# A change to a kernel

A Trainium2 kernel in Tile. Each change is traced through the code before it is run; then its result is given, and at the end why.

## The inputs

From the reference program:

~~~python
D_MODEL = 1024
BATCH = 1
SEQ = 256
DEPTH = 2
GRID_W = 64
Q_BLOCK = 128
HEAD_DIM = 64
ROPE_THETA = 10000.0
RMS_EPS = 1e-6
LN_EPS = 1e-5
A_HEADS = 4
A_KV_HEADS = 2
B_HEADS = 4
NA_WIN_H = 8
NA_WIN_W = 16
C_HEADS = 4
C_NOPE = 64
C_ROPE = 32
C_V = 64
C_Q_RANK = 192
C_KV_RANK = 128
D_CH = 256
CONV_W = 31
N_BRANCH = 4
MIX_W = 256
D_FF = 2816
N_EXPERTS = 8
TOP_K = 2
D_FF_EXPERT = 3584
ALPHA = (2 * DEPTH) ** 0.25
BETA = (8 * DEPTH) ** -0.25
D_IN = ((A_HEADS + 2 * A_KV_HEADS) * HEAD_DIM + 3 * B_HEADS * HEAD_DIM
        + C_Q_RANK + C_KV_RANK + C_ROPE + 2 * D_CH + N_BRANCH * D_MODEL)
kernel_name = 'hybrid_gated_encoder_block'
~~~

The reference program's inputs, by name, type and shape:

~~~text
x: float32 [1, 256, 1024]
ln_in_g: float32 [1024]
ln_in_b: float32 [1024]
w_in: float32 [2, 1024, 6240]
a_q_norm: float32 [2, 64]
a_k_norm: float32 [2, 64]
b_rpb: float32 [2, 4, 15, 31]
c_q_norm: float32 [2, 192]
c_kv_norm: float32 [2, 128]
c_w_uq: float32 [2, 192, 384]
c_w_ukv: float32 [2, 128, 512]
d_conv_w: float32 [2, 31, 1, 256]
d_conv_b: float32 [2, 256]
d_ln_g: float32 [2, 256]
d_ln_b: float32 [2, 256]
w_branch: float32 [2, 4, 256, 1024]
w_out: float32 [2, 1024, 1024]
ln_mix_g: float32 [2, 1024]
ln_mix_b: float32 [2, 1024]
ffn_w1: float32 [1, 1024, 2816]
ffn_w3: float32 [1, 1024, 2816]
ffn_w2: float32 [1, 2816, 1024]
moe_router: float32 [1, 1024, 8]
moe_w1: float32 [1, 8, 1024, 3584]
moe_w3: float32 [1, 8, 1024, 3584]
moe_w2: float32 [1, 8, 3584, 1024]
ln_ffn_g: float32 [2, 1024]
ln_ffn_b: float32 [2, 1024]
~~~

## The kernel

This version passes the check below.

~~~python
import math
from contextlib import ExitStack, nullcontext
import numpy as np
import concourse.bass as bass
import concourse.tile as tile
from concourse import mybir
from concourse.bass import ds
from concourse.masks import make_identity
F32 = mybir.dt.float32
F32R = mybir.dt.float32r
BF16 = mybir.dt.bfloat16
I32 = mybir.dt.int32
U32 = mybir.dt.uint32
AF = mybir.ActivationFunctionType
ALU = mybir.AluOpType
AX = mybir.AxisListType
PSUM = bass.MemoryType.PSUM
D = 1024
S = 256
DEPTH = 2
GRID_W = 64
FF = 2816
NE = 8
FFE = 3584
NU = 42
ALPHA = (2 * DEPTH) ** 0.25
LN_EPS = 1e-5
RMS_EPS = 1e-6
CONV = 31
PAD = CONV // 2
CAP = 128
NZ = 5
LAG = 2
AHEAD = 3
SM_G, SM_CQ, SM_CKV, SM_CW, SM_CB, SM_LG, SM_LB, SM_N = 0, 384, 386, 387, 449, 451, 453, 455
K_CA, K_SA, K_CC, K_SC, K_IO, K_N = 0, 128, 256, 320, 384, 512
def _units():
    seq = []
    for l in range(DEPTH):
        for c, n in (("A", 2048), ("Bqk", 2048)):
            seq += [((c, l, u), n) for u in range(2)]
        seq.append((("Bv", l, 0), 2048))
        seq += [(("C", l, u), 1408) for u in range(2)]
        seq += [(("glu", l, u), 2048) for u in range(2)]
        for n in range(4):
            seq += [(("gate", l, n, h, u), 2048) for h in range(2) for u in range(2)]
            seq.append((("branch", l, n), 2048))
        seq += [(("out", l, h, u), 2048) for h in range(2) for u in range(2)]
        if l == 0:
            seq += [(("f1", j, u), 2048) for j in range(FF // 256) for u in range(2)]
            seq += [(("f2", j), 2048) for j in range(FF // 256)]
    place, off = {}, 0
    for k, n in seq:
        place[k] = (off, n)
        off += 128 * n
    return place, off
PLACE, PRE = _units()
def trunk(tc, A, out):
    nc = tc.nc
    ctx = ExitStack()
    pool = lambda name, **kw: ctx.enter_context(tc.tile_pool(name=name, **kw))
    cst = pool("cst", bufs=1)
    rawp = pool("raw", bufs=4)
    wp = pool("w", bufs=3)
    xp = pool("x", bufs=2)
    lnp = pool("ln", bufs=1)
    zp = pool("z", bufs=1)
    small = pool("small", bufs=2)
    mm = pool("mm", bufs=4, space=PSUM)
    sps = pool("sps", bufs=2, space=PSUM)
    trp = pool("trp", bufs=2, space=PSUM)
    def f(ap):
        return ap.bitcast(F32)
    def load_gb(i):
        g = lnp.tile([128, 2 * D], F32, name="gb")
        nc.sync.dma_start(g[0:1], A["lnp"][i:i + 1])
        for c in (slice(0, D), slice(D, 2 * D)):
            nc.gpsimd.partition_broadcast(g[:, c], g[0:1, c])
        g = g.rearrange("p (a d) -> p a d", a=2)
        return g
    x_in = xp.tile([128, 2, D], F32, name="x")
    gb0 = load_gb(0)
    for t in range(2):
        nc.sync.dma_start(x_in[:, t], A["x"][t * 128:(t + 1) * 128, :])
    kc = cst.tile([128, K_N], F32, name="kc")
    ident = cst.tile([128, 128], F32, name="ident")
    make_identity(nc, ident)
    xh = cst.tile([128, 2, 8, 128], F32R, name="xh")
    xl = cst.tile([128, 2, 8, 128], F32R, name="xl")
    nhalf = cst.tile([128, 16], F32, name="nhalf")
    nc.vector.memset(nhalf, -0.5)
    def fetch(src, pool=None, tag="raw", bufs=None, n=2048, parts=1):
        raw = (pool or rawp).tile([128, 2048], F32, name="raw", tag=tag, **({"bufs": bufs} if bufs else {}))
        for i in range(parts):
            c = slice(i * n // parts, (i + 1) * n // parts)
            nc.sync.dma_start(raw[:, c], src[:, c])
        return raw
    def split(raw, n=2048, parts=2, eng=None):
        wh = wp.tile([128, 2048], F32R, name="wh")
        wl = wp.tile([128, 2048], F32R, name="wl")
        for i in range(parts):
            c = slice(i * n // parts, (i + 1) * n // parts)
            hilo(wh[:, c], wl[:, c], raw[:, c], eng)
        return wh, wl
    later, ahead = [], []
    def unit(*key):
        for _ in range(5):
            if later:
                later.pop(0)()
        if ahead:
            ahead.pop(0)()
        off, n = PLACE[key]
        src = A["wpre"]
        return split(fetch(bass.AP(tensor=src.tensor, offset=src.offset + off, ap=[[n, 128], [1, n]]), n=n), n)
    def hilo(hi, lo, src, eng=None):
        nc.scalar.activation(hi, src, AF.Copy)
        (eng or nc.vector).tensor_tensor(lo, src, f(hi), op=ALU.subtract)
    def mm3(ps, ops, start, stop):
        n = len(ops)
        for q, (i, j) in enumerate(((0, 2), (0, 3), (1, 2))):
            for k, o in enumerate(ops):
                nc.tensor.matmul(ps, o[i], o[j], start=start and q == 0 and k == 0, stop=stop and q == 2 and k == n - 1)
    def rsqrt(out, var, scale, eps):
        n = out.shape[-1]
        if scale is None:
            nc.vector.tensor_scalar(out, var, eps, None, op0=ALU.add)
        else:
            nc.vector.tensor_scalar(out, var, scale, eps, op0=ALU.mult, op1=ALU.add)
        nc.gpsimd.tensor_tensor(out, out, nhalf[:, :n], op=ALU.pow)
    def stats(xn):
        st = small.tile([128, 2, 6], F32, name="st")
        for h in range(2):
            nc.vector.bn_stats(st[:, h], xn[:, h * 512:(h + 1) * 512])
        mv = small.tile([128, 2], F32, name="mv")
        nc.vector.bn_aggr(mv, st.rearrange("p a b -> p (a b)"))
        rs = small.tile([128, 1], F32, name="rs")
        rsqrt(rs, mv[:, 1:2], None, LN_EPS)
        return mv[:, 0:1], rs
    def scaled(xn, gb, mean, rs):
        for h in range(2):
            c = slice(h * 512, (h + 1) * 512)
            nc.vector.scalar_tensor_tensor(xn[:, c], xn[:, c], mean, gb[:, 0, c],
                                           op0=ALU.subtract, op1=ALU.mult)
            nc.vector.scalar_tensor_tensor(xn[:, c], xn[:, c], rs, gb[:, 1, c],
                                           op0=ALU.mult, op1=ALU.add)
    def norm(xn, gb):
        scaled(xn, gb, *stats(xn))
    def norm_sums(xn, gb, sums):
        nm = small.tile([128, 2], F32, name="nmean")
        nc.vector.tensor_scalar(nm[:, 0:1], sums[:, 0:1], sums[:, 1:2], -1.0 / D, op0=ALU.add, op1=ALU.mult)
        nc.vector.tensor_scalar(nm[:, 1:2], nm[:, 0:1], 1.0 / 32, None, op0=ALU.mult)
        vs = small.tile([128, 2], F32, name="vs")
        rs = small.tile([128, 1], F32, name="rs")
        half = [slice(h * 512, (h + 1) * 512) for h in range(2)]
        for h in range(2):
            sq = sps.tile([128, 512], F32, name="s")
            nc.scalar.activation(sq, xn[:, half[h]], AF.Square, scale=1.0 / 32, bias=nm[:, 1:2],
                                 accum_out=vs[:, h:h + 1])
        for h in range(2):
            nc.vector.scalar_tensor_tensor(xn[:, half[h]], xn[:, half[h]], nm[:, 0:1], gb[:, 0, half[h]],
                                           op0=ALU.add, op1=ALU.mult)
        nc.vector.tensor_scalar(rs, vs[:, 0:1], vs[:, 1:2], LN_EPS, op0=ALU.add, op1=ALU.add)
        nc.gpsimd.tensor_tensor(rs, rs, nhalf[:, 0:1], op=ALU.pow)
        for h in range(2):
            nc.vector.scalar_tensor_tensor(xn[:, half[h]], xn[:, half[h]], rs, gb[:, 1, half[h]],
                                           op0=ALU.mult, op1=ALU.add)
            yield half[h]
    xn_t = [None]
    def residual_norm(t, x, ps, gb):
        if t == 0:
            xn_t[0] = xp.tile([128, 2, D], F32, name="x")
        xn = xn_t[0][:, t]
        for h in range(2):
            c = slice(h * 512, (h + 1) * 512)
            nc.vector.scalar_tensor_tensor(xn[:, c], x[:, c], ALPHA, ps[h], op0=ALU.mult, op1=ALU.add)
        norm(xn, gb)
        return xn
    def transposed(t, src):
        for j in range(2):
            ps = trp.tile([128, 4, 128], F32, name="tr")
            for i in range(4):
                k = 4 * j + i
                nc.tensor.transpose(ps[:, i], src[:, k * 128:(k + 1) * 128], ident)
            hilo(xh[:, t, 4 * j:4 * j + 4], xl[:, t, 4 * j:4 * j + 4], ps)
    def gemm_tok(keys, n, by_tile=False):
        ps = [mm.tile([128, 512], F32, name="mm") for _ in range(2)]
        per = 8 // len(keys)
        todo = []
        for u, key in enumerate(keys):
            w = unit(*key)
            todo += [(t, u, w) for t in range(2)]
            if not by_tile:
                part(todo, ps, per, n)
                todo = []
        part(sorted(todo, key=lambda a: a[0]), ps, per, n)
        return ps
    def part(todo, ps, per, n):
        for t, u, (wh, wl) in todo:
            ops = []
            for i in range(per):
                k = u * per + i
                w = slice(i * n, (i + 1) * n)
                ops.append((xh[:, t, k], xl[:, t, k], wh[:, w], wl[:, w]))
            mm3(ps[t][:, :n], ops, u == 0, (u + 1) * per == 8)
    def gemm_feat(keys):
        ps = [mm.tile([128, 2, 128], F32, name="mm") for _ in range(4)]
        for u, key in enumerate(keys):
            wh, wl = unit(*key)
            for b in range(4):
                ops = []
                for i in range(4):
                    k = u * 4 + i
                    w = slice(i * 512 + b * 128, i * 512 + (b + 1) * 128)
                    ops.append((wh[:, w], wl[:, w], xh[:, :, k], xl[:, :, k]))
                mm3(ps[b], ops, u == 0, u == 1)
        return [p.rearrange("p t c -> p (t c)") for p in ps]
    def rope(dst, src, tmp, cos, sin, n):
        h = n // 2
        heads = src.shape[1]
        b = [128, heads, n]
        nc.vector.tensor_tensor(tmp, src, cos[:, None, :].to_broadcast(b), op=ALU.mult)
        bh = [128, heads, h]
        nc.vector.tensor_tensor(dst[:, :, 0:h], src[:, :, h:n], sin[:, None, 0:h].to_broadcast(bh), op=ALU.mult)
        nc.vector.tensor_tensor(dst[:, :, h:n], src[:, :, 0:h], sin[:, None, h:n].to_broadcast(bh), op=ALU.mult)
        nc.vector.tensor_tensor(dst, dst, tmp, op=ALU.add)
    def blocks(*shapes):
        key = f"z{len(zs) % NZ}"
        z, off, out = zp.tile([128, 2048], F32, name="z", tag=key), 0, []
        zs.append(z)
        for p, a, n in shapes:
            out.append(z[:p, off:off + a * n].rearrange("p (a n) -> p a n", a=a))
            off += a * n
        return out
    zs = []
    def attend(pp, heads, qk, v, scale, bias, yh, yl):
        for h in heads:
            q, k = qk(h)
            sc = sps.tile([128, 2, S], F32, name="s")
            for t in range(2):
                nc.tensor.matmul(sc[:, t], q[:, t * 128:(t + 1) * 128], k, start=True, stop=True)
            m = scale
            p, pt = pp[h % 2]
            if bias is not None:
                nc.vector.scalar_tensor_tensor(p, sc, scale, bias(h), op0=ALU.mult, op1=ALU.add)
                sc, m = p, 1.0
            mx = small.tile([128, 2], F32, name="mx")
            nc.vector.tensor_reduce(mx, sc, axis=AX.X, op=ALU.max)
            nm = small.tile([128, 2], F32, name="nm")
            nc.vector.tensor_scalar(nm, mx, -m, None, op0=ALU.mult)
            sm = small.tile([128, 2], F32, name="sm")
            for t in range(2):
                nc.scalar.activation(p[:, t], sc[:, t], AF.Exp, scale=m, bias=nm[:, t:t + 1],
                                     accum_out=sm[:, t:t + 1])
            rc = small.tile([128, 2], F32, name="rc")
            nc.vector.reciprocal(rc, sm)
            for t in range(2):
                nc.vector.tensor_scalar(p[:, t], p[:, t], rc[:, t:t + 1], None, op0=ALU.mult)
            ptp = trp.tile([128, 2, S], F32, name="tr")
            for t in range(2):
                for kt in range(2):
                    nc.tensor.transpose(ptp[:, kt, t * 128:(t + 1) * 128], p[:, t, kt * 128:(kt + 1) * 128], ident)
            nc.scalar.activation(pt, ptp, AF.Copy)
            b = (h % 2) * 64
            yp = trp.tile([128, S], F32, name="tr")
            for kt in range(2):
                nc.tensor.matmul(yp[b:b + 64], v(h, kt), pt[:, kt], start=kt == 0, stop=kt == 1)
            hilo(yh[b:b + 64, h // 2], yl[b:b + 64, h // 2], yp[b:b + 64])
    def mixer(l, xs, gb):
        x = []
        with tc.tile_pool(name=f"mix{l}", bufs=1, reuse_waits="tile") as mp:
            with tc.manual_schedule() if l == 0 else nullcontext():
                pa = [mm.tile([128, 512], F32, name="mm") for _ in range(2)]
                wA = []
                for t in range(2):
                    x.append(xs(t))
                    wA.append(unit("A", l, t))
                    transposed(t, x[t])
                    part([(t, 0, wA[0])], pa, 4, 512)
                part([(0, 1, wA[1]), (1, 1, wA[1])], pa, 4, 512)
            if l == 0:
                nc.sync.dma_start(kc, A["kc"])
            two = (128, 2, S)
            qkA, vA, qkB = blocks((128, 3, S), (128, 2, 128), (128, 4, S))
            vB, p0, p1, pt0 = blocks(two, two, two, two)
            cw, cT = blocks((128, 1, 1280), (128, 3, S))
            cw = cw[:, 0]
            qC, kC = blocks((96, 4, S), (96, 4, S))
            vC, bb, pt1, sq = blocks(two, two, two, (128, 1, 384))
            sq = sq[:, 0]
            pp = ((p0, pt0), (p1, pt1))
            sm = mp.tile([128, SM_N], F32, name="smc")
            nc.sync.dma_start(sm, A["sm"][l])
            gt = gb()
            yT = lambda: (mp.tile([128, 2, S], F32R, name="yh", bufs=3),
                          mp.tile([128, 2, S], F32R, name="yl", bufs=3))
            for t in range(2):
                nc.scalar.activation(sq, pa[t][:, 0:384], AF.Square)
                nc.scalar.activation(vA[:, t], pa[t][:, 384:512], AF.Copy)
                ms = small.tile([128, 6], F32, name="ms")
                nc.vector.tensor_reduce(ms, sq.rearrange("p (h d) -> p h d", d=64), axis=AX.X, op=ALU.add)
                rsqrt(ms, ms, 1.0 / 64, RMS_EPS)
                xg = mp.tile([128, 384], F32, name="tk", bufs=2)
                nc.vector.tensor_tensor(xg, pa[t][:, 0:384], sm[:, SM_G:SM_G + 384], op=ALU.mult)
                xg = xg.rearrange("p (h d) -> p h d", d=64)
                tmp = sq.rearrange("p (h d) -> p h d", d=64)
                qk = mp.tile([128, 384], F32, name="tk", bufs=2)
                qk3 = qk.rearrange("p (h d) -> p h d", d=64)
                rope(qk3, xg, tmp, kc[:, K_CA + t * 64:K_CA + (t + 1) * 64],
                     kc[:, K_SA + t * 64:K_SA + (t + 1) * 64], 64)
                nc.vector.tensor_tensor(qk3, qk3, ms[:, :, None].to_broadcast([128, 6, 64]), op=ALU.mult)
                ps = trp.tile([128, 3, 128], F32, name="tr")
                for i in range(3):
                    nc.tensor.transpose(ps[:, i], qk[:, i * 128:(i + 1) * 128], ident)
                nc.scalar.activation(qkA[:, :, t * 128:(t + 1) * 128], ps, AF.Copy)
            pb = gemm_feat([("Bqk", l, 0), ("Bqk", l, 1)])
            for b in range(4):
                nc.scalar.activation(qkB[:, b], pb[b], AF.Copy)
            pv = gemm_tok([("Bv", l, 0)], 256)
            for t in range(2):
                nc.scalar.activation(vB[:, t], pv[t][:, :S], AF.Copy)
            yA = yT()
            lo64 = lambda h: slice((h // 2) * 64, (h // 2) * 64 + 64)
            attend(pp, range(4), lambda h: (qkA[lo64(h), h % 2], qkA[lo64(h), 2]),
                   lambda h, kt: vA[:, kt, lo64(h)], 0.125, None, *yA)
            nc.sync.dma_start(cw, A["cw"][l])
            pc = gemm_tok([("C", l, 0), ("C", l, 1)], 352)
            ca = mp.tile([128, 2, 352], F32, name="ca", tag="ca")
            for t in range(2):
                nc.scalar.activation(ca[:, t], pc[t][:, :352], AF.Copy)
                rc = small.tile([128, 2], F32, name="rcc")
                nc.vector.scalar_tensor_tensor(sq[:, 0:192], ca[:, t, 0:192], 1.0 / 192, ca[:, t, 0:192],
                                               op0=ALU.mult, op1=ALU.mult, accum_out=rc[:, 0:1])
                nc.vector.scalar_tensor_tensor(sq[:, 192:320], ca[:, t, 192:320], 1.0 / 128, ca[:, t, 192:320],
                                               op0=ALU.mult, op1=ALU.mult, accum_out=rc[:, 1:2])
                rsqrt(rc, rc, None, RMS_EPS)
                nc.vector.tensor_scalar(ca[:, t, 0:192], ca[:, t, 0:192], rc[:, 0:1], None, op0=ALU.mult)
                nc.vector.tensor_scalar(ca[:, t, 192:320], ca[:, t, 192:320], rc[:, 1:2], None, op0=ALU.mult)
                ps = trp.tile([128, 3, 128], F32, name="tr")
                nc.tensor.transpose(ps[:, 0], ca[:, t, 0:128], ident)
                nc.tensor.transpose(ps[0:64, 1], ca[:, t, 128:192], ident)
                nc.tensor.transpose(ps[:, 2], ca[:, t, 192:320], ident)
                tt = slice(t * 128, (t + 1) * 128)
                nc.vector.tensor_scalar(cT[:, 0, tt], ps[:, 0], sm[:, SM_CQ:SM_CQ + 1], None, op0=ALU.mult)
                nc.vector.tensor_scalar(cT[0:64, 1, tt], ps[0:64, 1], sm[0:64, SM_CQ + 1:SM_CQ + 2], None, op0=ALU.mult)
                nc.vector.tensor_scalar(cT[:, 2, tt], ps[:, 2], sm[:, SM_CKV:SM_CKV + 1], None, op0=ALU.mult)
            for t in range(2):
                tt = slice(t * 128, (t + 1) * 128)
                cos = kc[:, K_CC + t * 32:K_CC + (t + 1) * 32]
                sin = kc[:, K_SC + t * 32:K_SC + (t + 1) * 32]
                pq = mm.tile([128, 512], F32, name="mm")
                nc.tensor.matmul(pq[:, :384], cT[:, 0, tt], cw[:, 0:384], start=True, stop=False)
                nc.tensor.matmul(pq[:, :384], cT[0:64, 1, tt], cw[0:64, 384:768], start=False, stop=True)
                pk = mm.tile([128, 512], F32, name="mm")
                nc.tensor.matmul(pk, cT[:, 2, tt], cw[:, 768:1280], start=True, stop=True)
                qf = mp.tile([128, 384], F32, name="tk", bufs=2)
                qf3 = qf.rearrange("p (h d) -> p h d", d=96)
                nc.scalar.activation(qf, pq[:, :384], AF.Copy)
                tmp = sq
                t3 = tmp[:, 0:128].rearrange("p (h d) -> p h d", d=32)
                u3 = tmp[:, 128:256].rearrange("p (h d) -> p h d", d=32)
                rope(u3, qf3[:, :, 64:96], t3, cos, sin, 32)
                nc.vector.tensor_copy(qf3[:, :, 64:96], u3)
                kf = mp.tile([128, 384], F32, name="tk", bufs=2)
                kf3 = kf.rearrange("p (h d) -> p h d", d=96)
                nc.scalar.activation(kf3[:, :, 0:64], pk[:, 0:256].rearrange("p (h d) -> p h d", d=64), AF.Copy)
                nc.scalar.activation(vC[:, t], pk[:, 256:512], AF.Copy)
                k1 = tmp[:, 256:288].rearrange("p (h d) -> p h d", d=32)
                k2 = tmp[:, 288:320].rearrange("p (h d) -> p h d", d=32)
                rope(k2, ca[:, t, 320:352].rearrange("p (h d) -> p h d", d=32), k1, cos, sin, 32)
                nc.vector.tensor_copy(kf3[:, :, 64:96], k2.to_broadcast([128, 4, 32]))
                for dst, src in ((qC, qf), (kC, kf)):
                    ps = trp.tile([128, 4, 128], F32, name="tr")
                    for h in range(4):
                        nc.tensor.transpose(ps[0:96, h], src[:, h * 96:(h + 1) * 96], ident)
                    nc.scalar.activation(dst[:, :, tt], ps[0:96], AF.Copy)
            bt = {}
            def bias(h):
                nc.sync.dma_start(bb, A["biasB"][l, h])
                return bb
            yB = yT()
            hb = lambda h: slice((h % 2) * 64, (h % 2) * 64 + 64)
            attend(pp, range(4), lambda h: (qkB[hb(h), h // 2], qkB[hb(h), 2 + h // 2]),
                   lambda h, kt: vB[:, kt, h * 64:(h + 1) * 64], 0.125, bias, *yB)
            pg = gemm_feat([("glu", l, 0), ("glu", l, 1)])
            ud = mp.tile([128, 2, S + 2 * PAD], F32, name="ud")
            nc.vector.memset(ud, 0.0)
            for c in range(2):
                sg = mp.tile([128, S], F32, name="sg", bufs=2)
                nc.scalar.activation(sg, pg[2 + c], AF.Sigmoid)
                nc.vector.tensor_tensor(ud[:, c, PAD:PAD + S], pg[c], sg, op=ALU.mult)
            ac = mp.tile([128, 2, S], F32, name="ac", tag="ca")
            for c in range(2):
                w = lambda k, c=c: sm[:, SM_CW + c * CONV + k:SM_CW + c * CONV + k + 1]
                later.append(lambda c=c, w=w: nc.vector.tensor_scalar(
                    ac[:, c], ud[:, c, 0:S], w(0), sm[:, SM_CB + c:SM_CB + c + 1], op0=ALU.mult, op1=ALU.add))
                for k in range(1, CONV):
                    later.append(lambda c=c, k=k, w=w: nc.vector.scalar_tensor_tensor(
                        ac[:, c], ud[:, c, k:k + S], w(k), ac[:, c], op0=ALU.mult, op1=ALU.add))
            yC = yD = None
            merged = mp.tile([128, 2, D], F32, name="merged")
            for n in range(4):
                if n == 3:
                    while later:
                        later.pop(0)()
                    yD = yT()
                    dn = mp.tile([128, 2, S], F32, name="dn", tag="ud")
                    for t in range(2):
                        ps = trp.tile([128, S], F32, name="tr")
                        for c in range(2):
                            nc.tensor.transpose(ps[:, c * 128:(c + 1) * 128], ac[:, c, t * 128:(t + 1) * 128], ident)
                        st = small.tile([128, 2, 6], F32, name="st")
                        nc.vector.bn_stats(st[:, 0], ps)
                        mv = small.tile([128, 2], F32, name="mv")
                        nc.vector.bn_aggr(mv, st[:, 0])
                        rs = small.tile([128, 1], F32, name="rs")
                        rsqrt(rs, mv[:, 1:2], None, LN_EPS)
                        nc.vector.tensor_scalar(dn[:, t], ps, mv[:, 0:1], rs, op0=ALU.subtract, op1=ALU.mult)
                    for c in range(2):
                        ps = trp.tile([128, S], F32, name="tr")
                        for t in range(2):
                            nc.tensor.transpose(ps[:, t * 128:(t + 1) * 128], dn[:, t, c * 128:(c + 1) * 128], ident)
                        yd = mp.tile([128, S], F32, name="sg", bufs=2)
                        nc.scalar.activation(yd, ps, AF.Silu, scale=sm[:, SM_LG + c:SM_LG + c + 1],
                                             bias=sm[:, SM_LB + c:SM_LB + c + 1])
                        hilo(yD[0][:, c], yD[1][:, c], yd)
                gate = []
                for h in range(2):
                    pg = gemm_tok([("gate", l, n, h, 0), ("gate", l, n, h, 1)], 512)
                    g = mp.tile([128, 2, 512], F32, name="gate", bufs=3)
                    for t in range(2):
                        nc.scalar.activation(g[:, t], pg[t], AF.Copy)
                    nc.scalar.activation(g, g, AF.Sigmoid)
                    gate.append(g)
                if n == 1:
                    yC = yT()
                    attend(pp, range(4), lambda h: (qC[:, h], kC[:, h]),
                           lambda h, kt: vC[:, kt, h * 64:(h + 1) * 64], 96 ** -0.5, None, *yC)
                    if l == DEPTH - 1:
                        ahead.extend(lambda n=n: moe_raw.append(moe_fetch(n)) for n in range(NZ))
                yh, yl = (yA, yB, yC, yD)[n]
                wh, wl = unit("branch", l, n)
                for t in range(2):
                    for h in range(2):
                        ps = mm.tile([128, 512], F32, name="mm")
                        ops = []
                        for k in range(2):
                            w = slice(k * D + h * 512, k * D + (h + 1) * 512)
                            tt = slice(t * 128, (t + 1) * 128)
                            ops.append((yh[:, k, tt], yl[:, k, tt], wh[:, w], wl[:, w]))
                        mm3(ps, ops, True, True)
                        c = slice(h * 512, (h + 1) * 512)
                        if n == 0:
                            nc.vector.tensor_tensor(merged[:, t, c], ps, gate[h][:, t], op=ALU.mult)
                        else:
                            nc.vector.tensor_tensor(gate[h][:, t], ps, gate[h][:, t], op=ALU.mult)
                            nc.vector.tensor_tensor(merged[:, t, c], merged[:, t, c], gate[h][:, t], op=ALU.add)
                    if n == 3:
                        transposed(t, merged[:, t])
            po = [gemm_tok([("out", l, h, 0), ("out", l, h, 1)], 512, by_tile=h == 1) for h in range(2)]
            return lambda t: residual_norm(t, x[t], [po[0][t], po[1][t]], gt)
    def swiglu(fp, ps):
        s = fp.tile([128, 256], F32, name="fs", bufs=2)
        nc.scalar.activation(s, ps[:, 0:256], AF.Silu)
        nc.vector.tensor_tensor(s, ps[:, 256:512], s, op=ALU.mult)
        return s
    def ffn(xs, gb):
        with tc.tile_pool(name="ffn", bufs=1, reuse_waits="tile") as fp:
            x = []
            for t in range(2):
                x.append(xs(t))
                transposed(t, x[t])
            gt = gb()
            nj = FF // 256
            hh, hl = [], []
            z, = blocks((128, 4, 512))
            for _ in range(NZ - 1):
                zs.append(None)
            for j in range(nj):
                ps = gemm_tok([("f1", j, 0), ("f1", j, 1)], 512)
                tr = trp.tile([128, 2, S], F32, name="tr")
                for t in range(2):
                    s = swiglu(fp, ps[t])
                    for i in range(2):
                        nc.tensor.transpose(tr[:, i, t * 128:(t + 1) * 128], s[:, i * 128:(i + 1) * 128], ident)
                if j < 2:
                    a, b = (z[:, i].bitcast(F32R).rearrange("p (t s) -> p t s", t=2) for i in (2 * j, 2 * j + 1))
                else:
                    a = fp.tile([128, 2, S], F32R, name="hh", bufs=nj - 2)
                    b = fp.tile([128, 2, S], F32R, name="hl", bufs=nj - 2)
                hilo(a, b, tr)
                hh.append(a)
                hl.append(b)
            po = [[mm.tile([128, 512], F32, name="mm") for _ in range(2)] for _ in range(2)]
            def second(j, t, wh, wl):
                tt = slice(t * 128, (t + 1) * 128)
                for h in range(2):
                    ops = []
                    for k in range(2):
                        w = slice(k * D + h * 512, k * D + (h + 1) * 512)
                        ops.append((hh[j][:, k, tt], hl[j][:, k, tt], wh[:, w], wl[:, w]))
                    mm3(po[t][h], ops, j == 0, j == nj - 1)
            for j in range(nj - 2):
                w = unit("f2", j)
                for t in range(2):
                    second(j, t, *w)
            ws = [(j, unit("f2", j)) for j in (nj - 2, nj - 1)]
            for t in range(2):
                for j, w in ws:
                    second(j, t, *w)
            return lambda t: residual_norm(t, x[t], po[t], gt)
    order = []
    for j in range(FFE // 256 + LAG):
        order += [2 * j, 2 * j + 1] * (j < FFE // 256) + [28 + j - LAG] * (j >= LAG)
    moe_raw = []
    def moe_fetch(n):
        return fetch(A["wmoe"][0, order[n]], zp, f"z{n}")
    def moe(xs, gb):
        with tc.tile_pool(name="moe", bufs=1, reuse_waits="tile") as ep:
            nj = FFE // 256
            src = A["wmoe"]
            ready = {}
            count = [0]
            places = [(zp, f"z{n}", None) for n in range(NZ)] + [(rawp, "raw", None)] * 4 + [(ep, "raw2", None)]
            places += [(lnp, "gb", None), (xp, "x", None)]
            ring = len(places)
            def prefetch(i, p, tag, n):
                ready[0, order[i]] = fetch(src[0, order[i]], p, tag, n)
            def block(e, i, inner):
                last = e == NE - 1 and i in order[-2:]
                if inner:
                    raw = fetch(src[e, i], *places[count[0] % NZ])
                    count[0] += 1
                elif (e, i) in ready:
                    raw = ready.pop((e, i))
                else:
                    while places[count[0] % ring][1] == "gb" and (e * NU + order.index(i)) > NE * NU - 36:
                        count[0] += 1
                    raw = fetch(src[e, i], *places[count[0] % ring], parts=2 if last else 1)
                    count[0] += 1
                return split(raw, parts=2 if e == NE - 1 and i in order[-8:] else 1)
            for n in range(NZ, ring - 2):
                prefetch(n, *places[n])
            for n in range(NZ):
                ready[0, order[n]] = moe_raw[n]
            count[0] = ring - 2
            first_parts = []
            def first_split():
                first_parts.append(split(ready.pop((0, order[len(first_parts)])), eng=nc.gpsimd))
            iota = kc[:, K_IO:K_IO + 128]
            rt = ep.tile([128, 8, NE], F32, name="rt")
            nc.sync.dma_start(rt, A["router"])
            tri = ep.tile([128, 2, 128], BF16, name="tri")
            nc.vector.memset(tri, 1.0)
            nc.gpsimd.affine_select(tri[:, 0], tri[:, 0], pattern=[[1, 128]], compare_op=ALU.is_gt, fill=0.0,
                                    base=0, channel_multiplier=-1)
            xT = ep.tile([128, 2, 8, 128], F32, name="rxT", tag="xe")
            sh = [128, 2, NE]
            pos = ep.tile(sh, F32, name="pos")
            selb = ep.tile(sh, BF16, name="selb")
            top = ep.tile(sh, F32, name="top")
            idx = ep.tile([128, 2, 8], U32, name="idx")
            oh2 = ep.tile([128, 2, 2, NE], F32, name="oh2")
            pp = sps.tile([128, 2, NE], F32, name="s")
            x, lps, sel = [], [], []
            flat = lambda a, t: a[:, t].rearrange("p k c -> p (k c)")
            def logits(t, copies):
                lps.append(sps.tile([NE, 128], F32, name="s"))
                for j in range(2):
                    ps = trp.tile([128, 4, 128], F32, name="tr")
                    for i in range(4):
                        k = 4 * j + i
                        nc.tensor.transpose(ps[:, i], x[t][:, k * 128:(k + 1) * 128], ident)
                    copies[j](xT[:, t, 4 * j:4 * j + 4], ps)
                for j in range(2):
                    for k in range(4 * j, 4 * j + 4):
                        nc.tensor.matmul(lps[t], rt[:, k], xT[:, t, k], start=k == 0, stop=k == 7)
            def by_token(t):
                lgT = ep.tile([NE, 128], F32, name="lgT", tag="fs", bufs=2)
                nc.scalar.activation(lgT, lps[t], AF.Copy)
                lp = trp.tile([128, NE], F32, name="tr")
                nc.tensor.transpose(lp, lgT, ident[0:NE, 0:NE])
                lg = ep.tile([128, NE], F32, name="lg", bufs=2)
                nc.scalar.activation(lg, lp, AF.Copy)
                return lg
            def two(t, lg):
                nc.vector.max(top[:, t], lg)
                nc.vector.max_index(idx[:, t], top[:, t], lg)
                sel.append(ep.tile([128, NE], F32, name="sel", bufs=2))
                nc.vector.tensor_tensor(oh2[:, t], iota[:, None, 0:NE].to_broadcast([128, 2, NE]),
                                        idx[:, t, 0:2, None].to_broadcast([128, 2, NE]), op=ALU.is_equal)
                nc.vector.tensor_tensor(selb[:, t], oh2[:, t, 0], oh2[:, t, 1], op=ALU.add)
                if t:
                    nc.tensor.matmul(pp[:, 1], tri[:, 1], selb[:, 0], start=True, stop=False)
                nc.tensor.matmul(pp[:, t], tri[:, 0], selb[:, t], start=t == 0, stop=True)
                nc.vector.tensor_tensor(sel[t], oh2[:, t, 0], oh2[:, t, 1], op=ALU.add)
            def place(t):
                nc.vector.scalar_tensor_tensor(pos[:, t], pp[:, t], 1.0, sel[t], op0=ALU.add, op1=ALU.mult)
                nc.vector.tensor_scalar(pos[:, t], pos[:, t], 1.0, None, op0=ALU.subtract)
            def spin(n):
                ps = mm.tile([128, 512], F32, name="mm")
                for _ in range(n):
                    nc.tensor.matmul(ps[:, 0:256], tri[:, 1], tri.rearrange("p a c -> p (a c)"), start=True, stop=True)
            scopy = lambda dst, src: nc.scalar.activation(dst, src, AF.Copy)
            region = ExitStack()
            region.enter_context(tc.manual_schedule())
            first_split()
            x.append(xs(0))
            first_split()
            x.append(xs(1))
            scopy(flat(xh, 0), x[0])
            logits(0, (scopy, scopy))
            lg0 = by_token(0)
            logits(1, (scopy, nc.vector.tensor_copy))
            nc.vector.tensor_tensor(flat(xl, 0), x[0], f(flat(xh, 0)), op=ALU.subtract)
            hilo(flat(xh, 1), flat(xl, 1), x[1], nc.gpsimd)
            two(0, lg0)
            spin(3)
            place(0)
            first_split()
            lg1 = by_token(1)
            spin(4)
            two(1, lg1)
            spin(4)
            place(1)
            for t in range(2):
                nc.scalar.mul(x[t], x[t], ALPHA)
            gate = ep.tile(sh, F32, name="egate")
            w2 = ep.tile([128, 2], F32, name="rw2")
            w1 = ep.tile([128, 2], F32, name="rw1")
            acc = x
            sums = ep.tile([128, 2, 2], F32, name="sums")
            def weights(*_):
                nc.vector.tensor_scalar(w1, w2, 1.0, None, op0=ALU.add)
                nc.vector.reciprocal(w1, w1)
                nc.vector.tensor_tensor(w2, w2, w1, op=ALU.mult)
                for t in range(2):
                    nc.vector.tensor_scalar(gate[:, t], oh2[:, t, 0], w1[:, t:t + 1], None, op0=ALU.mult)
                    nc.vector.scalar_tensor_tensor(gate[:, t], oh2[:, t, 1], w2[:, t:t + 1], gate[:, t],
                                                   op0=ALU.mult, op1=ALU.add)
            def places_of(e, off):
                oh = ep.tile([128, 2, 256], F32R, name="ohe")
                for t in range(2):
                    for i in range(2):
                        nc.vector.tensor_scalar(oh[:, t, i * 128:(i + 1) * 128], iota, float(off),
                                                pos[:, t, e + i:e + i + 1], op0=ALU.add, op1=ALU.is_equal)
                return oh
            def gather(xe, oh, ks):
                for k in ks:
                    ps = mm.tile([128, 2, 256], F32, name="mm")
                    for b, a in enumerate((xh, xl)):
                        for t in range(2):
                            nc.tensor.matmul(ps[:, b], a[:, t, k], oh[:, t], start=t == 0, stop=t == 1)
                    if k % 2:
                        nc.scalar.activation(xe[:, k], ps, AF.Copy)
                    else:
                        nc.vector.tensor_copy(xe[:, k], ps)
            new_xe = lambda: ep.tile([128, 8, 2, 256], F32R, name="xe")
            class Expert:
                def __init__(self, e, oh, xe, inner=False):
                    self.e, self.oh, self.xe, self.inner = e, oh, xe, inner
                    self.s0 = (e % 2) * 128
                    self.ps, self.s, self.h, self.py = {}, {}, {}, None
                def first(self, j, u, wh, wl):
                    if u == 0:
                        self.ps[j] = mm.tile([128, 512], F32, name="mm")
                    c, ops = slice(self.s0, self.s0 + 128), []
                    for i in range(4):
                        w = slice(i * 512, (i + 1) * 512)
                        k = 4 * u + i
                        ops.append((self.xe[:, k, 0, c], self.xe[:, k, 1, c], wh[:, w], wl[:, w]))
                    mm3(self.ps[j], ops, u == 0, u == 1)
                def act(self, j):
                    self.s[j] = swiglu(ep, self.ps.pop(j))
                def turn(self, j):
                    s = self.s.pop(j)
                    tr = trp.tile([128, 2, 128], F32, name="tr")
                    for i in range(2):
                        nc.tensor.transpose(tr[:, i], s[:, i * 128:(i + 1) * 128], ident)
                    h = ep.tile([128, 2, 2, 128], F32R, name="eh", bufs=3)
                    hilo(h[:, 0], h[:, 1], tr)
                    self.h[j] = h
                def turn_places(self):
                    tr = trp.tile([128, 2, 128], F32, name="tr")
                    for t in range(2):
                        nc.tensor.transpose(tr[:, t], f(self.oh[:, t, self.s0:self.s0 + 128]), ident)
                    self.ohT = ep.tile([128, 2, 128], F32R, name="ohT")
                    nc.scalar.activation(self.ohT, tr, AF.Copy)
                def second(self, j, wh, wl):
                    if j == 0:
                        self.py = [sps.tile([128, 512], F32, name="s") for _ in range(2)]
                    h = self.h.pop(j)
                    for ks in ((0,), (1,)) if j == nj - 1 else ((0, 1),):
                        for half in range(2):
                            ops = []
                            for k in ks:
                                w = slice(k * D + half * 512, k * D + (half + 1) * 512)
                                ops.append((h[:, 0, k], h[:, 1, k], wh[:, w], wl[:, w]))
                            mm3(self.py[half], ops, j == 0, j == nj - 1 and 1 in ks)
                def evacuate(self):
                    inner = self.inner
                    self.y = ep.tile([128, 2, D], F32R, name="ey", tag="raw2" if inner else "ey")
                    for h in range(2):
                        c = slice(h * 512, (h + 1) * 512)
                        hilo(self.y[:, 0, c], self.y[:, 1, c], self.py[h])
                def add(self, *parts):
                    for t, h in parts or ((0, 0), (0, 1), (1, 0), (1, 1)):
                        c = slice(h * 512, (h + 1) * 512)
                        ps = mm.tile([128, 512], F32, name="mm")
                        nc.tensor.matmul(ps, self.ohT[:, t], self.y[:, 0, c], start=True, stop=False)
                        nc.tensor.matmul(ps, self.ohT[:, t], self.y[:, 1, c], start=False, stop=True)
                        nc.vector.scalar_tensor_tensor(acc[t][:, c], ps, gate[:, t, self.e:self.e + 1], acc[t][:, c],
                                                       op0=ALU.mult, op1=ALU.add, accum_out=sums[:, t, h:h + 1])
            oh, xe = places_of(0, 0), new_xe()
            nc.vector.tensor_tensor(w2, top[:, :, 1], top[:, :, 0], op=ALU.subtract)
            nc.scalar.activation(w2, w2, AF.Exp)
            gather(xe, oh, range(8))
            weights()
            region.close()
            pc = sps.tile([128, NE], F32, name="s")
            for t in range(2):
                nc.tensor.matmul(pc, tri[:, 1], selb[:, t], start=t == 0, stop=t == 1)
            most = ep.tile([128, 1], F32, name="most")
            nc.vector.tensor_reduce(most, pc, axis=AX.X, op=ALU.max)
            mosti = ep.tile([128, 1], I32, name="mosti")
            nc.vector.tensor_copy(mosti, most)
            over = nc.values_load(mosti[0:1, 0:1], min_val=0, max_val=S)
            steps = [(e, i) for e in range(NE) for i in order]
            after = {}
            def at(n, fn, *args):
                after.setdefault(n, []).append((fn, args))
            def next_pair(e):
                box[0] = (places_of(e, 0), None)
            def next_xe(ks):
                o, x2 = box[0]
                if x2 is None:
                    x2 = new_xe()
                    box[0] = (o, x2)
                gather(x2, o, ks)
            box = [None]
            parts, ex = {}, {}
            n0 = len(order)
            with tc.manual_schedule():
                for n in range(AHEAD):
                    parts[n] = first_parts[n]
                for n, (e, i) in enumerate(steps):
                    if n % n0 == 0:
                        if e % 2 == 0 and e:
                            oh, xe = box[0]
                        ex[e] = Expert(e, oh, xe)
                        at(n + 4, ex[e].turn_places) if e == 0 else None
                        if e:
                            p = ex.pop(e - 1)
                            at(n + 2, p.add, (0, 0), (0, 1))
                            at(n + 3, p.add, (1, 0), (1, 1))
                            at(n + 4, ex[e].turn_places)
                        if e % 2 and e + 1 < NE:
                            at(n + 8, next_pair, e + 1)
                            at(n + n0 - 3, next_xe, (0, 1, 2))
                            at(n + n0 - 2, next_xe, (3, 4, 5))
                            at(n + n0 - 1, next_xe, (6, 7))
                    x_ = ex[e]
                    if i < 28:
                        x_.first(i // 2, i % 2, *parts.pop(n))
                        if i % 2:
                            x_.act(i // 2)
                            at(n + 1, x_.turn, i // 2)
                    else:
                        x_.second(i - 28, *parts.pop(n))
                        if i == NU - 1:
                            x_.evacuate()
                    if n + AHEAD < len(steps):
                        parts[n + AHEAD] = block(*steps[n + AHEAD], False)
                    for fn, args in after.pop(n, ()):
                        fn(*args)
                    if n == len(steps) - 20:
                        gt = gb()
                ex[NE - 1].add()
                with tc.If(over > CAP):
                    for g in range(0, NE, 2):
                        oh, xe = places_of(g, CAP), new_xe()
                        gather(xe, oh, range(8))
                        for e in (g, g + 1):
                            x_ = Expert(e, oh, xe, inner=True)
                            x_.turn_places()
                            for i in order:
                                w = block(e, i, True)
                                if i < 28:
                                    x_.first(i // 2, i % 2, *w)
                                    if i % 2:
                                        x_.act(i // 2)
                                        x_.turn(i // 2)
                                else:
                                    x_.second(i - 28, *w)
                            x_.evacuate()
                            x_.add()
            for t in range(2):
                for c in norm_sums(acc[t], gt, sums[:, t]):
                    nc.sync.dma_start(out[t * 128:(t + 1) * 128, c], acc[t][:, c])
    def first(t):
        if t == 0:
            st_in[:] = [stats(x_in[:, i]) for i in range(2)]
        scaled(x_in[:, t], gb0, *st_in[t])
        return x_in[:, t]
    st_in = []
    xs = first
    for l in range(DEPTH):
        xs = mixer(l, xs, lambda l=l: load_gb(1 + 2 * l))
        if l % 2 == 0:
            xs = ffn(xs, lambda: load_gb(2))
    moe(xs, lambda: load_gb(4))
    ctx.close()
def _halves(n):
    return np.concatenate([np.arange(0, n, 2), np.arange(1, n, 2)])
def _constants():
    def table(rot):
        t = np.arange(S)
        nf = rot // 4
        inv = (np.float32(10000.0) ** (-np.arange(nf, dtype=np.float32) / np.float32(nf))).astype(np.float32)
        row = (t // GRID_W).astype(np.float32)
        col = (t % GRID_W).astype(np.float32)
        ang = np.concatenate([row[:, None] * inv, col[:, None] * inv], axis=-1).astype(np.float32)
        return np.cos(ang).astype(np.float32), np.sin(ang).astype(np.float32)
    kc = np.zeros((128, K_N), np.float32)
    for rot, c0, s0 in ((64, K_CA, K_SA), (32, K_CC, K_SC)):
        cos, sin = table(rot)
        for t in range(2):
            r = slice(t * 128, (t + 1) * 128)
            kc[:, c0 + t * rot:c0 + (t + 1) * rot] = np.concatenate([cos[r], cos[r]], axis=1)
            kc[:, s0 + t * rot:s0 + (t + 1) * rot] = np.concatenate([-sin[r], sin[r]], axis=1)
    kc[:, K_IO:K_IO + 128] = np.arange(128, dtype=np.float32)[None, :]
    return kc
def _layout(inp):
    w_in, w_br, w_out = (np.asarray(inp[k]) for k in ("w_in", "w_branch", "w_out"))
    f1, f3, f2 = (np.asarray(inp[k])[0] for k in ("ffn_w1", "ffn_w3", "ffn_w2"))
    wpre = np.empty((PRE,), np.float32)
    hv = _halves(64)
    qh = np.concatenate([h * 64 + hv for h in (0, 2, 1, 3)])
    colA = np.concatenate([qh, 256 + hv, 320 + hv, np.arange(384, 512)])
    colC = np.concatenate([np.arange(1280, 1600), 1600 + _halves(32)])
    start = {"Bqk": 512, "glu": 1632}
    for key, (off, n) in PLACE.items():
        kind = key[0]
        if kind in ("A", "Bqk", "C", "glu"):
            _, l, u = key
            rows = w_in[l, u * 512:(u + 1) * 512]
            if kind == "A":
                blk = rows[:, colA]
            elif kind == "C":
                blk = rows[:, colC]
            else:
                blk = rows[:, start[kind]:start[kind] + 512]
        elif kind == "Bv":
            blk = w_in[key[1]][:, 1024:1280]
        elif kind == "gate":
            _, l, b, h, u = key
            c = 2144 + b * D + h * 512
            blk = w_in[l, u * 512:(u + 1) * 512, c:c + 512]
        elif kind == "branch":
            blk = w_br[key[1], key[2]]
        elif kind == "out":
            _, l, h, u = key
            blk = w_out[l, u * 512:(u + 1) * 512, h * 512:(h + 1) * 512]
        elif kind == "f1":
            _, j, u = key
            r, c = slice(u * 512, (u + 1) * 512), slice(j * 256, (j + 1) * 256)
            blk = np.concatenate([f1[r, c], f3[r, c]], axis=1)
        else:
            blk = f2[key[1] * 256:(key[1] + 1) * 256]
        kt = blk.shape[0] // 128
        wpre[off:off + 128 * n] = blk.reshape(kt, 128, -1).transpose(1, 0, 2).reshape(-1)
    m1, m3, m2 = (np.asarray(inp[k])[0] for k in ("moe_w1", "moe_w3", "moe_w2"))
    nj = FFE // 256
    wmoe = np.empty((NE, NU, 128, 2048), np.float32)
    g = wmoe[:, :28].reshape(NE, nj, 2, 128, 4, 2, 256)
    for i, m in enumerate((m1, m3)):
        g[:, :, :, :, :, i, :] = m.reshape(NE, 2, 4, 128, nj, 256).transpose(0, 4, 1, 3, 2, 5)
    wmoe[:, 28:] = m2.reshape(NE, nj, 2, 128, D).transpose(0, 1, 3, 2, 4).reshape(NE, nj, 128, 2048)
    sm = np.zeros((DEPTH, 128, SM_N), np.float32)
    aq, ak = np.asarray(inp["a_q_norm"])[:, hv], np.asarray(inp["a_k_norm"])[:, hv]
    cq, ckv = np.asarray(inp["c_q_norm"]), np.asarray(inp["c_kv_norm"])
    cvw, cvb = np.asarray(inp["d_conv_w"]), np.asarray(inp["d_conv_b"])
    dg, db = np.asarray(inp["d_ln_g"]), np.asarray(inp["d_ln_b"])
    for l in range(DEPTH):
        for h in range(4):
            sm[l, :, h * 64:(h + 1) * 64] = aq[l]
        for h in range(2):
            sm[l, :, 256 + h * 64:256 + (h + 1) * 64] = ak[l]
        sm[l, :, SM_CQ] = cq[l, :128]
        sm[l, :64, SM_CQ + 1] = cq[l, 128:]
        sm[l, :, SM_CKV] = ckv[l]
        for c in range(2):
            r = slice(c * 128, (c + 1) * 128)
            sm[l, :, SM_CW + c * CONV:SM_CW + (c + 1) * CONV] = cvw[l, :, 0, r].T
            sm[l, :, SM_CB + c] = cvb[l, r]
            sm[l, :, SM_LG + c] = dg[l, r]
            sm[l, :, SM_LB + c] = db[l, r]
    uq, ukv = np.asarray(inp["c_w_uq"]), np.asarray(inp["c_w_ukv"])
    cu = np.concatenate([h * 96 + np.concatenate([np.arange(64), 64 + _halves(32)]) for h in range(4)])
    ck = np.concatenate([h * 128 + np.arange(64) for h in range(4)] + [h * 128 + 64 + np.arange(64) for h in range(4)])
    cw = np.zeros((DEPTH, 128, 1280), np.float32)
    cw[:, :, 0:384] = uq[:, :128][:, :, cu]
    cw[:, :64, 384:768] = uq[:, 128:][:, :, cu]
    cw[:, :, 768:1280] = ukv[:, :, ck]
    rpb = np.asarray(inp["b_rpb"])
    rows = S // GRID_W
    tok = np.arange(S)
    r, c = tok // GRID_W, tok % GRID_W
    dr = r[None, :] - r[:, None] + 7
    dc = np.clip(c[None, :] - c[:, None] + 15, 0, 30)
    c0 = np.clip(c - 8, 0, GRID_W - 16)
    ok = (c[None, :] >= c0[:, None]) & (c[None, :] < c0[:, None] + 16)
    bias = np.full((DEPTH, 4, S, S), -1.0e30, np.float32)
    qi, ki = np.nonzero(ok)
    bias[:, :, qi, ki] = rpb[:, :, dr[qi, ki], dc[qi, ki]]
    biasB = bias.reshape(DEPTH, 4, 2, 128, S).transpose(0, 1, 3, 2, 4)
    lnp = np.stack([np.stack([np.asarray(inp[n + "_g"])[l] if l is not None else np.asarray(inp[n + "_g"]),
                              np.asarray(inp[n + "_b"])[l] if l is not None else np.asarray(inp[n + "_b"])])
                    for n, l in (("ln_in", None), ("ln_mix", 0), ("ln_ffn", 0), ("ln_mix", 1), ("ln_ffn", 1))]).reshape(-1, 2 * D)
    router = np.asarray(inp["moe_router"])[0].reshape(8, 128, NE).transpose(1, 0, 2)
    arrays = {"x": np.asarray(inp["x"])[0], "wpre": wpre, "wmoe": wmoe, "sm": sm, "cw": cw, "biasB": biasB,
              "lnp": lnp, "router": router, "kc": _constants()}
    return {k: np.ascontiguousarray(v) for k, v in arrays.items()}
def kernel(**inputs):
    import concourse.bacc as bacc
    from concourse.bass_utils import run_bass_kernel_spmd
    arrays = _layout(inputs)
    nc = bacc.Bacc("TRN2", target_bir_lowering=False, num_devices=1)
    aps = {k: nc.dram_tensor(k, v.shape, mybir.dt.from_np(v.dtype), kind="ExternalInput").ap()
           for k, v in arrays.items()}
    out = nc.dram_tensor("y", (S, D), F32, kind="ExternalOutput").ap()
    with tile.TileContext(nc) as tc:
        trunk(tc, aps, out)
    r = run_bass_kernel_spmd(nc, [arrays], core_ids=[0])
    return r.results[0]["y"].reshape(1, S, D)
~~~

## The check

Each version is built for the chip and then run in the instruction-level simulator with its race detector on. The run must end, and the outputs must be finite and agree with the reference within bounds. A version can fail by a data race, a semaphore race, a deadlock, NaN or inf, wrong values, a read of memory that it has not written, or a refusal by the build. The simulator fills memory that was never written with NaN and refuses most reads of bytes that still belong to an earlier tile. Tile gives a tile its slot at its first write; tiles of one tag take their slots in the order in which the code first writes them, while other ready work may be reordered; a deadlock over slots is found when the kernel is built.

## Change 1, to the kernel above

~~~diff
--- before.py
+++ after.py
@@ -521,14 +521,15 @@
             ready = {}
             count = [0]
             places = [(zp, f"z{n}", None) for n in range(NZ)] + [(rawp, "raw", None)] * 4 + [(ep, "raw2", None)]
-            places += [(lnp, "gb", None), (xp, "x", None)]
+            first_places = places
+            places = places[:2] + [(lnp, "gb", None), (xp, "x", None)] + places[2:]
             ring = len(places)
             def prefetch(i, p, tag, n):
                 ready[0, order[i]] = fetch(src[0, order[i]], p, tag, n)
             def block(e, i, inner):
                 last = e == NE - 1 and i in order[-2:]
                 if inner:
-                    raw = fetch(src[e, i], *places[count[0] % NZ])
+                    raw = fetch(src[e, i], zp, f"z{count[0] % NZ}")
                     count[0] += 1
                 elif (e, i) in ready:
                     raw = ready.pop((e, i))
@@ -539,10 +540,9 @@
                     count[0] += 1
                 return split(raw, parts=2 if e == NE - 1 and i in order[-8:] else 1)
             for n in range(NZ, ring - 2):
-                prefetch(n, *places[n])
+                prefetch(n, *first_places[n])
             for n in range(NZ):
                 ready[0, order[n]] = moe_raw[n]
-            count[0] = ring - 2
             first_parts = []
             def first_split():
                 first_parts.append(split(ready.pop((0, order[len(first_parts)])), eng=nc.gpsimd))
~~~

### Trace

1. Hunks.
- Hunk 1a: `first_places` keeps the ten-entry list z0..z4, raw×4, raw2. The new `places` is [z0, z1, gb, x, z2, z3, z4, raw, raw, raw, raw, raw2], and `ring` stays 12.
- Hunk 1b: the inner fetch names `zp, f"z{count[0] % NZ}"` directly.
- Hunk 2a: `prefetch` reads `first_places[n]`.
- Hunk 2b: `count[0] = ring - 2` is removed, so `count` starts at 0. Tags touched: z0–z4, gb, x, raw, raw2.

2. Prefetch: n = 5..9 gives raw×4 and raw2, as before. Inner fetch: the old `places[count % 5]` was (zp, z0..z4, None), and the new call leaves `bufs=None`. The starting phase does not differ either. Each inner fetch is split at once in `block`, so any z phase frees its slot.

3. Fetch sequence. `order` has 28+14 = 42 entries and `steps` has 336. Steps 0..9 come from `ready`: steps 0–2 through `first_split`, and steps 3–9 through `block` at n = 0..6. The first ring fetch is step 10, at n = 7.
- Old places for steps 10, 11, 12, 13: gb, x, z0, z1.
- New places for steps 10..21: z0, z1, gb, x, z2, z3, z4, raw×4, raw2.
- Step s uses `places[(s-10) % 12]` until a skip occurs.

4. Can a new fetch wait on a slot whose release comes later in the code?
- z0 and z1 held `moe_raw[0]` and `moe_raw[1]`, both read by `first_split` before the loop.
- z2 (step 14) held `moe_raw[2]`, read by the third `first_split`.
- z3 and z4 (steps 15, 16) were split at n = 0, 1.
- The four raw tiles (steps 5–8) are split at n = 2..5, before steps 17–20 are fetched at n = 14..17.
- raw2 (step 9) is split at n = 6 and reused at n = 18.
- From then on, `block` splits each tile directly after `fetch`, so every previous holder's readers precede the new write.

5. Tag gb, `lnp` bufs=1, at step 12. The holder is `load_gb(3)`, last read by `scaled` inside `xs(1)`, before the loop. The raw tile [128,2048] F32 matches [128, 2*D] in size.

6. Tag x, `xp` bufs=2, at step 13. The x tiles in order are x_in, the mixer-0 output, the ffn output and the mixer-1 output. The last of these is `acc`, live to the end. The ffn output is last read by `residual_norm` in `xs(1)`, so one slot is free. Each later x-tag fetch needs only the previous raw tile's release, which follows its own split.

7. Does a gb fetch land after `gt = gb()`? If so, it would wait for `gt`, which is read only in `norm_sums` after the loop, and that would be a cycle.
- `gt` is written at n = 316, after `block` for step 319.
- The guard is `e * NU + order.index(i) > NE * NU - 36`, that is s > 300.
- gb has index 2, so s−10 ≡ 2 (mod 12), s = 12, 24, …, 300.
- s = 300 is not greater than 300, so it fetches into gb at n = 297 and is split there, before n = 316.
- At s = 312 the count is 302, and 302 % 12 = 2, so the guard skips to x (303), leaving count 304.
- Steps 313..322 use counts 304..313. Step 323 meets 314 (314 % 12 = 2) and skips to 315, leaving 316.
- Steps 324..333 use 316..325. Step 334 meets 326 and skips to x (327). Step 335 uses 328, index 4, z2.
- No gb fetch follows s = 300, because the guard tests the tag name and not the index.

8. The `If` block. The count enters at 329, and 329 % 5 = 4, so fetches run z4, z0, and onward. Every outer z tile has been split before the `If`. Without the edit in hunk 1b, `places[count % 5]` would reach gb, which holds `gt`; the direct `zp` name avoids that. The inner `ey` tile uses tag raw2. The last outer raw2 fetch is count 323, step 331, split at n = 328, so the slot is free.

9. Data. The source `src[e, i]` is unchanged in every fetch. With `parts=2` for steps 334 and 335, both column halves are written before `split` reads them. No new tags or sizes appear, so SBUF use is the same. No PSUM tile is altered.

10. Queue order. The fetches from step 10 on all go on `nc.sync` in code order under `manual_schedule`. Each one's slot has its last reader earlier in the code: for steps 12 and 13 the reads inside `xs(1)`, otherwise a split. That split waits on wh/wl slots (bufs=3, `AHEAD = 3`), freed by `parts.pop(n)` matmuls written before the `block` call. The `load_gb(4)` DMA waits on the split of step 300, which comes earlier.

11. Weighing. The change reorders the slots of the ring without changing data or space. The riskiest access is a gb-slot fetch near `gt = gb()`, closed by `while places[count[0] % ring][1] == "gb" and ... > NE * NU - 36`. The inner path is closed by the direct z tag. The version should pass.

Verdict before the run: it passes the check (chance of passing: 91 in 100).

### Result

The version passed the check.

## Why change 1 passed

A near version deadlocked:

~~~text
DeadlockException: Deadlock detected!
Tile raw_13249 (needed by I-13124, BassTileConditionalBlock from kernel.py::778) is waiting for a slot of tag 'gb' of pool 'ln' (bufs=1); all of that tag's slots are held by gb_12698.
If the tiles on a line above must be live at the same time, raise bufs= for their tag or give some of them another tag.
  line 931, in kernel: with tile.TileContext(nc) as tc:
~~~

From that version to this one:

~~~diff
--- before.py
+++ after.py
@@ -530,5 +530,5 @@
                 last = e == NE - 1 and i in order[-2:]
                 if inner:
-                    raw = fetch(src[e, i], *places[count[0] % NZ])
+                    raw = fetch(src[e, i], zp, f"z{count[0] % NZ}")
                     count[0] += 1
                 elif (e, i) in ready:
~~~

The reordered `places` puts `(lnp, "gb", None)` at index 2, inside the first `NZ` = 5 entries. Pool `ln` has `bufs=1`, and `gt = gb()` holds that slot from n = 316 until `norm_sums`, which stands after `tc.If(over > CAP)`. The rule comes from the code and the message: a raw tile of tag gb written in that span waits for a release that itself needs the block to finish.

Two lines keep gb free. Outer fetches are covered by the `while` guard on the tag name `"gb"`: the last gb fetch is step 300, and steps 312, 323 and 334 skip to x. Inner fetches bypass that guard and are covered by `fetch(src[e, i], zp, f"z{count[0] % NZ}")`.

The near version kept `*places[count[0] % NZ]`. The count enters the block at 329, so the indices run 4, 0, 1, 2, and the fourth inner fetch, count 332, asks for gb. The message fits: `raw_13249`, needed by the conditional block, waits for tag 'gb', held by `gb_12698`. That is `gt`: only `load_gb` names a tile `gb`, and `load_gb(4)` is its last call before the block. In the original kernel the same line was safe because `places[0:5]` were z0 to z4. That deadlock is found while building, so no program reaches a chip. The simulator pass settles nothing about the chip.

The trace in hindsight. Steps 7 and 8 decided it: the counts 302, 314 and 326 for the skips, 329 at entry to the `If`, and raw2 at count 323, step 331, all recount correctly. Step 8 named the very fault of the near version, `places[count % 5]` reaching gb while `gt` holds it, and the near run confirms it. Step 10 rested on the behaviour of `manual_schedule`, which is not printed; the pass settles that this build has no slot cycle.

To carry over. When a list of pool tags is reordered, check every use that indexes it by position, such as `places[count[0] % NZ]`, and test whether it can now reach a single-slot tag whose holder is read only later in the code.
